# A change to a kernel

A Trainium2 kernel in raw Bass. Each change is traced through the code before it is run; then its result is given, and at the end why.

## The inputs

From the reference program:

~~~python
D_MODEL = 1024
BATCH = 1
SEQ = 256
DEPTH = 2
DEC_BATCH = 8
DEC_SEQ = 8
PAST_LEN = 2048
PAGE_SIZE = 128
D_MIX = D_MODEL
D_A = D_MIX // 2
N_A = 64
H_A = D_A // N_A
D_B = D_MIX - D_A
H_B = 4
DK_B = D_B // H_B
R_W = 64
R_A = 64
R_G = 128
RWKV_COLS = 3 * D_A + R_W + R_A + R_G
MLSTM_COLS = 4 * D_B + 2 * H_B
IN_COLS = RWKV_COLS + MLSTM_COLS
RWKV_SPLITS = [D_A, 2 * D_A, 3 * D_A, 3 * D_A + R_W, 3 * D_A + R_W + R_A]
MLSTM_SPLITS = [2 * D_B, 3 * D_B, 4 * D_B, 4 * D_B + H_B]
CONV_W = 4
CHUNK = 64
D_FF = 2816
ALPHA = (2.0 * DEPTH) ** 0.25
BETA = (8.0 * DEPTH) ** -0.25
LN_EPS = 1e-5
GN_EPS = 64e-5
MH_EPS = 1e-6
kernel_name = 'hymba_rwkv7_mlstm_macaron_deepnorm_step'
~~~

The reference program's inputs, by name, type and shape:

~~~text
x_prompt: float32 [1, 256, 1024]
x_sample: float32 [8, 8, 1024]
state_shift: float32 [2, 8, 1792]
state_wkv: float32 [2, 8, 8, 64, 64]
state_conv: float32 [2, 8, 3, 1024]
state_C: float32 [2, 8, 4, 128, 128]
state_n: float32 [2, 8, 4, 128]
state_m: float32 [2, 8, 4]
ffn1_wg: float32 [2, 1024, 2816]
ffn1_wu: float32 [2, 1024, 2816]
ffn1_wd: float32 [2, 2816, 1024]
ln1_g: float32 [2, 1024]
ln1_b: float32 [2, 1024]
w_in: float32 [2, 1024, 3848]
mu_shift: float32 [2, 1792]
w0: float32 [2, 512]
w2: float32 [2, 64, 512]
a0: float32 [2, 512]
a2: float32 [2, 64, 512]
g2: float32 [2, 128, 512]
k_k: float32 [2, 512]
k_a: float32 [2, 512]
r_k: float32 [2, 8, 64]
gn_g: float32 [2, 512]
gn_b: float32 [2, 512]
conv_w: float32 [2, 4, 1024]
conv_b: float32 [2, 1024]
i_bias: float32 [2, 4]
f_bias: float32 [2, 4]
mh_g: float32 [2, 512]
w_out: float32 [2, 1024, 1024]
ln2_g: float32 [2, 1024]
ln2_b: float32 [2, 1024]
ffn2_wg: float32 [2, 1024, 2816]
ffn2_wu: float32 [2, 1024, 2816]
ffn2_wd: float32 [2, 2816, 1024]
ln3_g: float32 [2, 1024]
ln3_b: float32 [2, 1024]
~~~

## The kernel

This version passes the check below. Parts that the changes do not touch are left out, as marked.

~~~python
import math
from contextlib import ExitStack
import concourse.bass as bass
from concourse import mybir
ALU = mybir.AluOpType
ACT = mybir.ActivationFunctionType
F32 = mybir.dt.float32
F32R = mybir.dt.float32r
AX_X = mybir.AxisListType.X
P = 128
NEG = -1e30
E_HALF = math.exp(-0.5)
class Signal:
    def __init__(self, sem, n, head=0):
        self.sem, self.n, self.head = sem, n, head
    def by(self, L, k):
        return L * self.n + (self.head + k)
def hymba_kernel(nc, I, O):
    DEPTH, DM, FF = I["ffn1_wg"].shape
    TP = I["x_prompt"].shape[1]
    SB, ST, _ = I["x_sample"].shape
    TS = SB * ST
    T = TP + TS
    HA, NA = I["state_wkv"].shape[2:4]
# ... lines 25 to 29 left out
    LN_EPS, GN_EPS, MH_EPS = 1e-5, 64e-5, 1e-6
# ... lines 31 to 34 left out
    CH = 64
    NPC = TP // CH
    NCH = NPC + 1
    NJ = DA // P
    NRW = 3 * NJ + 2
    NQK = 2 * DB // P
    NIN = NQK + 2 * HB + NRW
# ... lines 42 to 50 left out
    RS = 4
# ... lines 52 to 54 left out
    WI = U1 + FFN
    WO = WI + NIN
    U2 = WO + KT
    NPOS = U2 + FFN
    LOOK = 3
# ... lines 60 to 66 left out
    with ExitStack() as ctx:
        def sb(name, shape, dt=F32):
            return ctx.enter_context(nc.sbuf_tensor(name, shape, dt))
        def signal(name, n, head=0):
            return Signal(ctx.enter_context(nc.semaphore(name)), n, head)
# ... lines 72 to 79 left out
            xl = split.enter_context(nc.sbuf_tensor("xl", [P, KT, T], F32R))
        spare = sb("spare", [P, 2 * KT * T])
        z = sb("z", [P, KT, T])
        ident = sb("ident", [P, P])
# ... lines 84 to 98 left out
        V_MU = 0
# ... lines 100 to 138 left out
        gnst = area(3888, 2, NCH * NJ)
# ... lines 140 to 152 left out
        ar = area(5384, NJ, NCH, 2, CH)
# ... lines 154 to 167 left out
        uv = area(16584, NCH, NJ, 2, CH)
# ... lines 169 to 177 left out
        yr = area(7944, NCH, NJ, NA)
        slot = lambda c: (c + 1) % NCH
        state = area(9224, 2, NJ, NA)
        sdec = area(9736, NJ, NA)
        rsb = area(9992, NJ, NA)
        ysq = area(10248, NJ, NA)
# ... lines 184 to 199 left out
        s0 = area(12744, SB, NJ, NA)
# ... lines 201 to 206 left out
        wkv_out = area(5384, SB, NJ, NA)
        pwkv_out = area(7432, NJ, NA)
        ya = area(21064, NJ, T)
        PART = [slice(q * CH, (q + 1) * CH) for q in range(2)]
        bank = [ctx.enter_context(nc.psum_tensor(f"bank{i}", [P, 512], F32)) for i in range(8)]
# ... lines 212 to 289 left out
        hvar_ready = signal("hvar_ready", 2)
        hsd_ready = signal("hsd_ready", 2)
        h_ready = signal("h_ready", 2)
        vmask_ready = signal("vmask_ready", HB)
        left_mm = signal("left_mm", 13)
# ... lines 295 to 301 left out
        NLV = [6] * NPC + [3]
        NSTEP = sum(NLV)
# ... lines 304 to 308 left out
        side_copied = signal("side_copied", 24)
# ... lines 310 to 312 left out
        samples_mm = signal("samples_mm", 4)
# ... lines 314 to 316 left out
        u_mm = signal("u_mm", NPC)
        u_ready = signal("u_ready", 2 * NPC)
        y_mm = signal("y_mm", NPC)
        y_ready = signal("y_ready", NPC)
        rs_ready = signal("rs_ready", 1)
        us_ready = signal("us_ready", 2)
        ys_ready = signal("ys_ready", 1)
        s_mm = signal("s_mm", NPC)
        s_ready = signal("s_ready", NPC)
        memory_terms = signal("memory_terms", NJ)
# ... lines 327 to 333 stand in the diff
        ya_ready = signal("ya_ready", NJ)
        yb_hi = signal("yb_hi", 1)
        yb_split = signal("yb_split", 1)
        ya_hi = signal("ya_hi", NJ)
        ya_split = signal("ya_split", NJ)
# ... lines 339 to 346 left out
        def seqs(ap):
            s = ap.shape
            names = " ".join(f"q{i}" for i in range(len(s) - 1))
            return ap.rearrange(f"{names} (b t) -> {names} b t", t=ST)
# ... lines 351 to 355 left out
        def bcast(ap, dim, n):
            sh = list(ap.shape)
            sh[dim] = n
            return ap.broadcast_to(sh)
# ... lines 360 to 367 left out
        def heads4(b, at=0):
            return b[:, at * NJ * CH:(at + 1) * NJ * CH].rearrange("p (j v) -> p j v", j=NJ)
# ... lines 370 to 485 left out
        LEFT = (("C", 0), ("C", 1), ("C", 2), ("C", 3), ("H", 0), ("H", 1), ("C", 4), ("C", 5), ("C", 6), ("C", 7),
                ("N", 0), ("T", 0), ("H", 2))
        NLEFT = len(LEFT)
        def left_over(pe, L, u):
            kind, i = LEFT[u]
            b = bank[4 + u % 3]
            if u == 0:
                pe.wait_ge(num_ready.sem, num_ready.by(L, NTT))
                pe.wait_ge(inter_read.sem, inter_read.by(L, 1))
            if u >= 3:
                pe.wait_ge(left_done.sem, left_done.by(L, u - 2))
            if kind == "C":
                pe.wait_ge(vmask_ready.sem, vmask_ready.by(L, i // 2 + 1))
                last = pe.matmul(b[:, :], kt[0:TS, 2, i // 2, :], vmask[(i // 2) % 2][:, 4 * (i % 2):4 * (i % 2) + 4, :],
                                 start=True, stop=True)
            elif kind == "H":
                pe.wait_ge(h_ready.sem, h_ready.by(L, 1 if i < 2 else 2))
                rows = TT[i][1]
                for h in range(HB):
                    last = turn(pe, b[:, h * rows:(h + 1) * rows], num[0:rows, i, h, 0:DK])
            elif kind == "N":
                for h in range(HB):
                    last = pe.matmul(b[:, h * SB:(h + 1) * SB], kt[0:TS, 2, h, :], bmask[0:TS, :],
                                     start=True, stop=True)
            else:
                pe.wait_ge(left_done.sem, left_done.by(L, u))
                last = turn(pe, b[0:HB + SB * HB, 0:P], nout[:, :])
            last.then_inc(left_mm.sem, 1)
        VALUES, KEYS, RVS, ENDS, MEMS = 1, 1 + NCH, 1 + 3 * NCH, 4 + 3 * NCH, 5 + 3 * NCH
        NSIDE = MEMS + SB // 2
        SIDE_AT = [*range(KEYS), *range(KEYS + 3, NSIDE + 3)]
        RV = ((0, 1), (2, 3), (NPC,))
        def side(pe, L, k):
            if k == 0:
                pe.wait_ge(kv_ready.sem, kv_ready.by(L, 4))
            else:
                pe.wait_ge(side_copied.sem, side_copied.by(L, k))
# ... lines 523 to 576 left out
        def product(pe, L, n):
            lv, c = LEVELS[n]
            pe.wait_ge(x_copied.sem, x_copied.by(L, max(LEVELS.index((lv - 1, c)) + 1, NCH - 1)))
# ... lines 580 to 598 left out
        def scores_of_chunk(pe, L, c):
# ... lines 600 to 605 left out
            for j in range(NJ):
                for q, part in enumerate(PART):
                    for kind in range(2):
                        mm = pe.matmul(bank[score_bank(c) + q][PART[q ^ kind], j * P:(j + 1) * P],
                                       bk[part, j, c, kind, :], ar[part, j, c, :, :].rearrange("p s t -> p (s t)"),
# ... lines 611 to 614 left out
            return 2 * ((c + 1) % 2)
        def own_part_of_y(pe, out, c):
            for j in range(NJ):
                for q, part in enumerate(PART):
# ... lines 619 to 633 stand in the diff
                for q, part in enumerate(PART):
                    last = pe.matmul(bank[3][PART[1 - q], j * NA:(j + 1) * NA], s0sum[part, j, 0, :],
                                     ident[part, part], start=True, stop=True)
            last.then_inc(samples_mm.sem, 1)
        def samples_u(pe, L):
            pe.wait_ge(rs_ready.sem, rs_ready.by(L, 1))
            for j in range(NJ):
                for q, part in enumerate(PART):
                    last = pe.matmul(bank[3][part, j * NA:(j + 1) * NA], xti(q, NPC, j), rsb_s[PART[1 - q], j, :],
                                     start=True, stop=True)
            last.then_inc(samples_mm.sem, 1)
        def samples_y(pe, L):
            pe.wait_ge(us_ready.sem, us_ready.by(L, 2))
            own_part_of_y(pe, bank[3], NPC)
            for j in range(NJ):
                for part in PART:
# ... lines 650 to 659 stand in the diff
            for b in range(SB):
                for q, part in enumerate(PART):
                    last = pe.matmul(bank[4 + j][part, b * NA:(b + 1) * NA], s0[part, b, j, :],
                                     decay[part, b, j, :], start=False, stop=(b == SB - 1), skip_group_check=True)
            last.then_inc(ss_mm.sem, 1)
        def recurrence(pe, L):
            for c in range(NPC):
                if c == 0:
                    pe.wait_ge(x_copied.sem, x_copied.by(L, NSTEP))
                    pe.wait_ge(side_copied.sem, side_copied.by(L, ENDS))
                    rhs = yr[:, slot(0), :, :]
                else:
                    pe.wait_ge(s_ready.sem, s_ready.by(L, c))
                    for j in range(NJ):
                        for q, part in enumerate(PART):
                            last = pe.matmul(bank[0][PART[1 - q], j * NA:(j + 1) * NA], ar[part, j, c, 0, :],
# ... lines 676 to 686 stand in the diff
                    for q, part in enumerate(PART):
                        last = pe.matmul(bank[1][part, j * NA:(j + 1) * NA], xti(q, c, j), rhs[PART[1 - q], j, :],
# ... lines 689 to 702 stand in the diff
                        last = pe.matmul(bank[0][part, (NJ + j) * NA:(NJ + j + 1) * NA], bkt[c][:, j, q, :],
                                         uv[:, c, j, q, :], start=True, stop=True)
                last.then_inc(s_mm.sem, 1)
                if c:
                    pe.wait_ge(y_ready.sem, y_ready.by(L, c))
                last = own_part_of_y(pe, bank[2], c)
                if c:
                    for j in range(NJ):
                        for part in PART:
# ... lines 712 to 719 stand in the diff
                for j in range(NJ):
                    for c in chunks_:
                        for part in PART:
# ... lines 723 to 734 stand in the diff
            keys_of_tile(pe, L, 1)
            scores_of_chunk(pe, L, 1)
            keys_of_tile(pe, L, 2)
            values_of_tile(pe, L, 0)
# ... lines 739 to 744 left out
            pe.wait_ge(score_ready.sem, score_ready.by(L, 2 * NCH))
            for n in range(NSTEP):
                if n < NCH:
                    first_growth(pe, L, n)
                else:
                    product(pe, L, n)
                    if n > NCH:
                        grow(pe, L, n - 1)
                if n in SIDE_AT:
                    side(pe, L, SIDE_AT.index(n))
                if n in NUM_AT:
                    tile_values(pe, L, NUM_AT.index(n))
                if n in SCORES_AT:
                    tile_scores(pe, L, 1 + SCORES_AT.index(n))
                if n in HEAD_AT:
                    samples_of_head(pe, L, HEAD_AT.index(n))
                for u in range(NLEFT):
                    if LEFT_AT[u] == n:
                        left_over(pe, L, u)
            grow(pe, L, NSTEP - 1)
            recurrence(pe, L)
# ... lines 766 to 772 stand in the diff
            if t == 0:
                act.wait_ge(vec_ready.sem, vec_ready.by(L, 1))
            b, mu = bank[t % RS], vec[:, V_MU + n:V_MU + n + 1]
            act.activation(tails[:, :, n], b[:, TP - 1:T:ST], ACT.Copy)
            act.activation(rm[:, n, 1:TP], b[:, 0:TP - 1], ACT.Identity, scale=mu)
            act.activation(seqs(rm[:, n, TP:T])[:, :, 1:ST], seqs(b[:, TP:T])[:, :, 0:ST - 1], ACT.Identity,
                           scale=mu).then_inc(prev_ready.sem, 1)
        def mlstm_tile_out(act, L, t):
# ... lines 781 to 783 left out
            if kind == "v":
                last = act.activation(mv[:, n, :], b[:, 0:T], ACT.Copy)
            elif kind == "o":
                last = act.activation(og[:, n, :], b[:, 0:T], ACT.Copy)
            else:
                act.activation(pq[n][:, LEAD:S0C], b[:, 0:TP], ACT.Copy)
# ... lines 790 to 793 left out
        def silu_of(act, L, n):
# ... lines 795 to 797 left out
            act.activation(seqs(qk[:, n, TP:T]), hist(c)[:, :, 0:ST], ACT.Silu).then_inc(qk_ready.sem, 1)
        def lora_out(act, L, pair):
            act.wait_ge(lora_mm.sem, lora_mm.by(L, pair + 1))
            for i in range(2):
                j = 2 * pair + i
                act.activation(lw[:, j, :], bank[4 + i][:, 0:T], ACT.Sigmoid, bias=vec[:, V_W0 + j:V_W0 + j + 1])
                last = act.activation(aa[:, j, :], bank[6 + i][:, 0:T], ACT.Sigmoid,
                                      bias=vec[:, V_A0 + j:V_A0 + j + 1])
            last.then_inc(lora_ready.sem, 1)
        def scaled_keys(act, L):
# ... lines 808 to 811 left out
            act.activation(kksq[:, :, :], kk[:, :, :], ACT.Square).then_inc(kk_sq.sem, 1)
# ... lines 813 to 822 left out
        def logarithms(act, L):
            act.drain()
            act.activation(row[:, 2, :], row[:, 2, :], ACT.Ln, bias=ones[0:HB, 0:1]).then_inc(lnf_ready.sem, 1)
# ... lines 826 to 849 left out
        def copy_values(act, L, n):
            rows = TT[n][1]
            act.wait_ge(kv_turned.sem, kv_turned.by(L, NTT + n + 1))
            act.activation(va[0:rows, n, :, 0:DK], bank[(7, 4, 5)[n]][0:rows, :].rearrange("p (h d) -> p h d", h=HB),
                           ACT.Copy).then_inc(kv_ready.sem, 1)
# ... lines 855 to 867 left out
        def copy_nums(act, L, n):
# ... lines 869 to 872 left out
            act.activation(num[0:rows, n, 3, :], bank[5][0:rows, 0:DK + 1], ACT.Copy).then_inc(num_ready.sem, 1)
        def head_roots(act, L, g):
            act.wait_ge(hvar_ready.sem, hvar_ready.by(L, g + 1))
# ... lines 876 to 879 left out
        def copy_side(act, L, k):
# ... lines 881 to 891 left out
            elif k < ENDS:
                chunks_ = RV[k - RVS]
                last = act.activation(yr[:, slot(chunks_[0]):slot(chunks_[-1]) + 1, :, :].rearrange(
                    "p c j v -> p (c j v)"), b[:, 0:len(chunks_) * NJ * NA], ACT.Copy)
            elif k < MEMS:
                for i, (s0_, s1_) in enumerate(END_ROWS):
                    rows = slice(0, (s1_ - s0_) * END_BLOCK)
                    last = act.activation(ctail[rows, i, :], b[rows, i * P:(i + 1) * P], ACT.Copy)
            else:
                i = k - MEMS
                last = act.activation(s0[:, 2 * i:2 * i + 2, :, :].rearrange("p b j v -> p (b j v)"), b[:, :],
                                      ACT.Copy)
            last.then_inc(side_copied.sem, 1)
        def copy_growth(act, L, n):
            lv, c = LEVELS[n]
            act.wait_ge(x_mm.sem, x_mm.by(L, n + 1))
            for q in range(2):
                rows = slice(0, P) if lv < NLV[c] - 1 else PART[1 - q]
# ... lines 910 to 949 stand in the diff
            for n in range(NTT):
                copy_values(act, L, n)
            output_gate(act, L)
            for n in range(NSTEP):
                if n < NCH:
                    copy_growth(act, L, n)
                if n in SIDE_AT:
                    copy_side(act, L, SIDE_AT.index(n))
                if n >= NCH:
                    copy_growth(act, L, n)
                if n in WEIGHTS_AT:
                    tile_weights(act, L, WEIGHTS_AT.index(n))
                if n in NUMS_OUT_AT:
                    copy_nums(act, L, NUMS_OUT_AT.index(n))
                if n in ROOTS_AT:
                    head_roots(act, L, ROOTS_AT.index(n))
            scalar_recurrence(act, L, split_hi)
# ... lines 967 to 977 left out
        def presets(dve, L):
# ... lines 979 to 981 left out
            mu = vec[:, V_MU:V_MU + NRW].rearrange("p (n o) -> p n o", o=1)
# ... lines 983 to 988 left out
        def rwkv_tile_mixed(dve, L, t):
            n = RT[t]
            dve.wait_ge(prev_ready.sem, prev_ready.by(L, t + 1))
            dve.scalar_tensor_tensor(out=rm[:, n, :], in0=bank[t % RS][:, 0:T], scalar=omu[:, n:n + 1],
                                     in1=rm[:, n, :], op0=ALU.mult, op1=ALU.add).then_inc(shift_ready.sem, 1)
# ... lines 994 to 1002 left out
        def gate_sums(dve, L):
# ... lines 1004 to 1031 left out
            stt(out=seqs(row[:, 2, TP:T]), in0=seqs(g_[:, TP:T]), scalar=LOG_KSCALE,
                in1=per_seq(m_[:, TP + ST - 1:T:ST]), op0=ALU.add, op1=ALU.subtract).then_inc(rows_ready.sem, 1)
# ... lines 1034 to 1056 left out
        def decayed_queries(dve, L):
# ... lines 1058 to 1060 left out
            dve.tensor_copy(dlast[:, :, NPC:NPC + SB], e1[:, :, TP + ST - 1:T:ST]).then_inc(dlast_ready.sem, 1)
        def exclusive_sums(dve, L):
            dve.wait_ge(rk_mm.sem, rk_mm.by(L, 1))
            dve.tensor_tensor(e2[:, :, :], cum[:, :, :], lw[:, :, :], ALU.subtract).then_inc(cumx_ready.sem, 1)
# ... lines 1065 to 1181 left out
        def head_spreads(dve, L, g):
# ... lines 1183 to 1185 left out
            if g == 0:
                dve.wait_ge(side_copied.sem, side_copied.by(L, RVS))
# ... lines 1188 to 1195 left out
            dve.tensor_scalar(stat(2), stat(2), MH_EPS, None, ALU.add).then_inc(hvar_ready.sem, 1)
        def head_scaled(dve, L, g):
            rows, tiles, n, stat, heads, wide = head_views(g)
            dve.wait_ge(hsd_ready.sem, hsd_ready.by(L, g + 1))
            dve.reciprocal(stat(3), stat(3))
            dve.drain()
            dve.tensor_tensor(stat(3), stat(3), stat(0), ALU.mult)
            dve.drain()
            dve.tensor_tensor(heads[:, :, 0:DK], heads[:, :, 0:DK], wide(stat(3)), ALU.mult).then_inc(h_ready.sem, 1)
        def left_over_done(dve, L, u):
            kind, i = LEFT[u]
            b = bank[4 + u % 3]
            dve.wait_ge(left_mm.sem, left_mm.by(L, u + 1))
            if kind == "C":
                h, half = i // 2, i % 2
                for k in range(4):
                    s = 4 * half + k
                    at = h * TS + s * ST + ST - 1
                    last = dve.scalar_tensor_tensor(out=C0[:, h, s, :], in0=C0[:, h, s, :], scalar=rexp[:, at:at + 1],
                                                    in1=b[:, k * DK:(k + 1) * DK], op0=ALU.mult, op1=ALU.add)
            elif kind == "H":
                at, rows = TT[i]
                if i == 0:
                    dve.wait_ge(og_ready.sem, og_ready.by(L, 1))
                last = dve.tensor_tensor(og[:, :, at:at + rows], b[:, 0:HB * rows].rearrange("p (h t) -> p h t", h=HB),
                                         og[:, :, at:at + rows], ALU.mult)
            elif kind == "N":
                dve.tensor_copy(nout[:, 0:HB], Caug[:, :, DK])
                nb = nout[:, HB:HB + SB * HB].rearrange("p (b h) -> p b h", b=SB)
                dec = rexp[:, 0:HB * TS].rearrange("p (h b t) -> p b h t", h=HB, t=ST)[:, :, :, ST - 1]
                dve.tensor_tensor(nb, n0[:, :, :], dec, ALU.mult)
                dve.drain()
                last = dve.tensor_tensor(nb, nb, b[:, 0:HB * SB].rearrange("p (h b) -> p b h", h=HB), ALU.add)
            else:
                last = dve.tensor_copy(nrow[:, :], b[0:HB + SB * HB, 0:P])
            last.then_inc(left_done.sem, 1)
        def mix_lo(dve, L, j):
            if j == 0:
                dve.wait_ge(ss_mm.sem, ss_mm.by(L, NJ))
# ... lines 1235 to 1270 stand in the diff
                    last = dve.tensor_copy(state[:, 1, :, :], heads4(bank[0], 1))
                else:
                    last = tt(state[:, (c + 1) % 2, :, :], sdec[:, :, :], heads4(bank[0], 1), ALU.add)
                last.then_inc(s_ready.sem, 1)
                if c + 1 < NPC:
                    dve.drain()
# ... lines 1277 to 1299 stand in the diff
                dve.reciprocal(sd, sd)
                dve.drain()
                ys = yr[:, first:first + n, :, :].rearrange("p c j v -> p (c j) v")
                tt(ys, ys, bcast(sd.rearrange("p (n o) -> p n o", o=1), 2, NA), ALU.mult).then_inc(yn_ready.sem, 1)
            for n in range(LOOK):
                split_lo(WO + n)
            dve.wait_ge(y_back.sem, y_back.by(L, 1))
            stt(out=ya[:, 0, :], in0=bank[0][:, 0:T], scalar=col(V_GG, 0), in1=bonus[:, 0, :], op0=ALU.mult,
                op1=ALU.add)
            for j in range(NJ):
                dve.drain()
                stt(out=ya[:, j, :], in0=ya[:, j, :], scalar=col(V_GB, j), in1=gg[:, j, :], op0=ALU.add,
                    op1=ALU.mult).then_inc(ya_ready.sem, 1)
                if j + 1 < NJ:
                    stt(out=ya[:, j + 1, :], in0=bank[j + 1][:, 0:T], scalar=col(V_GG, j + 1),
                        in1=bonus[:, j + 1, :], op0=ALU.mult, op1=ALU.add)
# ... lines 1316 to 1318 left out
        def vector_mixers(dve, L, split_lo):
# ... lines 1320 to 1334 left out
            for n in range(NCH, NSTEP):
                lv, c = LEVELS[n]
                if n in LOGS_AT:
                    tile_logs(dve, L, LOGS_AT.index(n))
                dve.wait_ge(t1_mm.sem, t1_mm.by(L, n - NCH + 1))
                tt(t1[:, c, :, :], heads4(bank[n % 2]), level_mask(lv), ALU.mult).then_inc(t1_ready.sem, 1)
                if n in PRODUCTS_AT:
                    tile_products(dve, L, PRODUCTS_AT.index(n))
                if n in ADDED_AT:
                    memory_added(dve, L, ADDED_AT.index(n))
                if n in QUERIES_AT:
                    own_queries(dve, L, 2 + QUERIES_AT.index(n))
                if n == INTER_AT:
                    inter_sums(dve, L)
                if n in MEANS_AT:
# ... lines 1350 to 1357 stand in the diff
            vector_recurrence(dve, L, split_lo)
        LOGS_AT = (5, 10, 15)
        PRODUCTS_AT = (6, 11, 16)
        ADDED_AT = (8, 13)
        QUERIES_AT = (18, 19)
# ... lines 1363 to 1369 stand in the diff
            pool.affine_select(out=ident[:, :], in_=ident[:, :], compare_op=ALU.not_equal, fill=1.0, base=0,
                               pattern=[[-1, P]], channel_multiplier=1)
            pool.drain()
            pool.nop().then_inc(ident_ready.sem, 1)
# ... lines 1374 to 1489 left out
        def memory_term(pool, L, j):
            own = bcast(bmask[:, :].rearrange("p (b o) -> p b o", o=1), 2, NA)
            for q in range(2):
                src = bcast(bkt[NPC][:, j, q:q + 1, :], 1, SB)
                last = pool.tensor_tensor(bktm[j][q], src, own, ALU.mult)
            last.then_inc(memory_terms.sem, 1)
        def pool_mixers(pool, L):
# ... lines 1497 to 1535 left out
            for j in range(NJ):
                pool.tensor_tensor(decay[:, :, j, :], bcast(id64[:, :].rearrange("p (o t) -> p o t", o=1), 1, SB),
                                   bcast(dlast[:, j, NPC:NPC + SB].rearrange("p (b o) -> p b o", o=1), 2, NA),
                                   ALU.mult)
            pool.drain()
            pool.wait_ge(side_copied.sem, side_copied.by(L, RVS))
            pool.wait_ge(h_ready.sem, h_ready.by(L, 1))
            masked_values(pool, L, 0)
            pool.wait_ge(num_mm.sem, num_mm.by(L, NTT))
            masked_values(pool, L, 1)
            pool.wait_ge(left_mm.sem, left_mm.by(L, 2))
            masked_values(pool, L, 2)
# ... lines 1548 to 1560 stand in the diff
            dma(lay(O["p_n"]).rearrange("l b h d -> (l b h) d"), nrow[0:HB, :]).then_inc(n_out.sem, 16)
            dma(lay(O["s_n"]).rearrange("l b h d -> (l b h) d"), nrow[HB:HB + SB * HB, :]).then_inc(n_out.sem, 16)
            pool.wait_ge(sw_ready.sem, sw_ready.by(L, NJ + 1))
            carry(pool)
            dma(lay(O["p_wkv"]).rearrange("l b (j q) v k -> (q v) (l b j) k", q=2), pwkv_out[:, :, :]).then_inc(
                wkv_left.sem, 16)
            dma(lay(O["s_wkv"]).rearrange("l b (j q) v k -> (q v) (l b j) k", q=2),
                wkv_out[:, :, :, :].rearrange("p b j k -> p (b j) k")).then_inc(wkv_left.sem, 16)
        def slot_of(L, p):
            return (L * NPOS + p) % RS
        def each(eng, first, count, body):
# ... lines 1572 to 1574 left out
                    for u in range(RS):
                        body(first + u, i)
            else:
                for u in range(RS * turns):
                    body(first + u, 0)
# ... lines 1580 to 1586 stand in the diff
            tok = [I["x_prompt"][0, 0:P, :], I["x_prompt"][0, P:2 * P, :],
                   I["x_sample"].rearrange("b t d -> (b t) d")]
            for n, (_, rows) in enumerate(TT):
                sp.dma_start(xrows[0:rows, n, :], tok[n]).then_inc(rows_in[n].sem, 16)
            for L in range(DEPTH):
                def load(p, i, src):
                    slot = slot_of(L, p)
                    dst = raw[:, slot, :].rearrange("p (k n) -> p k n", n=src.shape[-1])
                    if L or p >= RS:
                        sp.wait_ge(lo_ready.sem, lo_ready.by(L, RS * i + p - RS + 1))
                    sp.dma_start(dst, src).then_inc(raw_in[slot].sem, 16)
# ... lines 1598 to 1618 left out
                sp.wait_ge(lo_ready.sem, lo_ready.by(L, WO))
# ... lines 1620 to 1622 left out
                sp.wait_ge(side_copied.sem, side_copied.by(L, VALUES))
# ... lines 1624 to 1627 left out
                sp.wait_ge(side_copied.sem, side_copied.by(L, MEMS))
# ... lines 1629 to 1633 left out
                for h in range(HB):
                    sp.wait_ge(left_done.sem, left_done.by(L, LEFT.index(("C", 2 * h + 1)) + 1))
# ... lines 1636 to 1652 left out
        def _(pe):
# ... lines 1654 to 1661 left out
            for L in range(DEPTH):
# ... lines 1663 to 1674 left out
                def first_chunks(base, which, outs):
# ... lines 1676 to 1678 left out
                    for k in range(KT + 1):
                        if k < KT:
                            pe.wait_ge(xh_ready.sem, xh_ready.by(L, before + k + 1))
                            for n in range(LOOK):
                                slot = slot_of(L, base + n)
# ... lines 1684 to 1693 left out
                def first_mixes():
                    pe.wait_ge(sw_ready.sem, sw_ready.by(L, NJ))
                    pe.wait_ge(yb_split.sem, yb_split.by(L, 1))
                    order = [*range(NJ, KT), *range(NJ)]
                    for n in range(LOOK):
                        pe.wait_ge(lo_ready.sem, lo_ready.by(L, WO + n + 1))
# ... lines 1700 to 1711 left out
                def ln_sums(which):
                    sums = LN_SUMS[which]
# ... lines 1714 to 1719 left out
                def ffn(base, f, which):
# ... lines 1721 to 1734 left out
                    if f == 0:
                        pe.wait_ge(vrows_in.sem, vrows_in.by(L, 16 * 17))
                        pe.transpose(bank[7][:, 0:NV1], vrow1[0:NV1, :], ident[0:NV1, 0:NV1])
                        pe.transpose(bank[7][:, NV1:NV1 + NV2], vrow2[0:NV2, :],
                                     ident[0:NV2, 0:NV2]).then_inc(vec_turned.sem, 1)
# ... lines 1740 to 1799 left out
                for p in range(WO + LOOK, WO + KT):
                    if p == WO + 3:
                        pe.wait_ge(sw_ready.sem, sw_ready.by(L, NJ + 1))
                    if p - WO >= 4:
                        pe.wait_ge(z_ready.sem, z_ready.by(L, KT + p - WO - 3))
# ... lines 1805 to 1816 left out
        def _(act):
            act.wait_ge(ident_ready.sem, 1)
            act.activation(early, ident[0:1, 0:1], ACT.Copy)
            for L in range(DEPTH):
                def split_hi(p, i=0):
                    slot = slot_of(L, p)
                    act.wait_ge(raw_in[slot].sem, 16 * (i + (L * NPOS + p) // RS + 1))
                    if L or p >= RS:
                        act.wait_ge(used.sem, used.by(L, RS * i + p - RS + 1))
                    act.activation(whi[:, slot, :], raw[:, slot, :], ACT.Copy).then_inc(hi_ready.sem, 1)
                def squares(first, last, which):
                    for o in range(first, last):
                        act.wait_ge(z_ready.sem, z_ready.by(L, which * KT + o + 1))
                        act.activation(sq[:, o, :], z[:, o, :], ACT.Square).then_inc(sq_ready.sem, 1)
                def layer_norm(which):
                    act.activation(early, sq[0:1, 0, 0:1], ACT.Ln)
                    act.wait_ge(stats_ready.sem, stats_ready.by(L, which + 1))
                    act.activation(rstd, LN_SUMS[which][0][:, 0:T], ACT.Square).then_inc(msq_ready.sem, 1)
# ... lines 1835 to 1840 left out
                    for o in range(KT):
                        act.wait_ge(norm_ready.sem, norm_ready.by(L, which * KT + o + 1))
                        if not last_norm:
                            act.activation(xh[:, o, :], z[:, o, :], ACT.Identity,
                                           bias=vec[:, g0 + KT + o:g0 + KT + o + 1]).then_inc(xh_ready.sem, 1)
                    for o in range(KT):
                        act.activation(x[:, o, :], z[:, o, :], ACT.Identity,
                                       bias=vec[:, g0 + KT + o:g0 + KT + o + 1]).then_inc(xf_ready.sem, 1)
                def ffn(base, f, which, follow):
# ... lines 1850 to 1861 left out
                    if f == 0:
                        act.wait_ge(vec_turned.sem, vec_turned.by(L, 1))
                        act.activation(vec[:, :], bank[7][:, 0:NV1 + NV2], ACT.Copy).then_inc(vec_ready.sem, 1)
# ... lines 1865 to 1871 left out
                if L == 0:
                    for k in range(KT):
                        act.wait_ge(x0_ready.sem, k + 1)
                        act.activation(xh[:, k, :], x[:, k, :], ACT.Copy).then_inc(x0_hi.sem, 1)
# ... lines 1876 to 1921 left out
            for n, (_, rows) in enumerate(TT):
                act.wait_ge(end_turned.sem, 2 * n + 2)
                act.activation(xrows[0:rows, n, 4 * P:8 * P], bank[2 * n + 1][0:rows, :], ACT.Copy).then_inc(
                    end_high.sem, 1)
        @block.vector
        def _(dve):
# ... lines 1928 to 1932 left out
            for L in range(DEPTH):
                def split_lo(p, i=0):
                    slot = slot_of(L, p)
                    dve.wait_ge(hi_ready.sem, hi_ready.by(L, RS * i + p + 1))
                    dve.tensor_tensor(wlo[:, slot, :], raw[:, slot, :], whi[:, slot, :].bitcast(F32),
                                      ALU.subtract).then_inc(lo_ready.sem, 1)
                def residual(first, last, which, c, b0, done):
                    dve.wait_ge(xf_ready.sem, xf_ready.by(L, which * KT))
                    for o in range(first, last):
                        dve.wait_ge(used.sem, used.by(L, done(o)))
                        dve.scalar_tensor_tensor(out=z[:, o, :], in0=bank[b0 + (o - first) % 4][:, 0:T], scalar=c,
                                                 in1=x[:, o, :], op0=ALU.mult, op1=ALU.add).then_inc(
                            z_ready.sem, 1)
                def layer_norm(which):
                    eps = LN_EPS / ALPHA ** 2
                    sums = [b[:, 0:T] for b in LN_SUMS[which]]
# ... lines 1949 to 1962 left out
                    def low(o):
                        dve.wait_ge(xh_ready.sem, xh_ready.by(L, which * KT + o + 1))
                        dve.scalar_tensor_tensor(out=xl[:, o, :], in0=z[:, o, :],
                                                 scalar=vec[:, g0 + KT + o:g0 + KT + o + 1],
                                                 in1=xh[:, o, :].bitcast(F32), op0=ALU.add,
                                                 op1=ALU.subtract).then_inc(x_ready.sem, 1)
# ... lines 1969 to 2065 left out
        def _(pool):
            make_identity(pool)
            for k in range(KT):
                pool.wait_ge(x0_hi.sem, k + 1)
                pool.tensor_tensor(xl[:, k, :], x[:, k, :], xh[:, k, :].bitcast(F32), ALU.subtract).then_inc(
                    x0_low.sem, 1)
            for L in range(DEPTH):
                start_layer(pool, L)
                def hidden_lo(f):
                    def one(k, i):
# ... lines 2076 to 2078 left out
                        pool.tensor_tensor(at(hl), hval[:, k % 2, :], at(hh).bitcast(F32), ALU.subtract).then_inc(
# ... lines 2080 to 2127 left out
~~~

## The check

Each version is built for the chip and then run in the instruction-level simulator with its race detector on. The run must end, and the outputs must be finite and agree with the reference within bounds. A version can fail by a data race, a semaphore race, a deadlock, NaN or inf, wrong values, a read of memory that it has not written, or a refusal by the build. The simulator fills memory that was never written with NaN and refuses most reads of bytes that still belong to an earlier tile.

## Change 1, to the kernel above

~~~diff
--- before.py
+++ after.py
@@ -327,7 +327,9 @@
         ss_mm = signal("ss_mm", NJ + 1)
         sw_ready = signal("sw_ready", NJ + 1)
         wkv_left = signal("wkv_left", 32)
-        gvar_ready = signal("gvar_ready", 2)
+        gmean_ready = signal("gmean_ready", NCH)
+        gdev_ready = signal("gdev_ready", NCH)
+        gvar_ready = signal("gvar_ready", NCH)
         gsd_ready = signal("gsd_ready", 2)
         yn_ready = signal("yn_ready", 2)
         y_back = signal("y_back", 1)
@@ -619,15 +621,16 @@
                     last = pe.matmul(out[part, j * NA:(j + 1) * NA], scores[:, c, j, q, 1, :], uv[:, c, j, q, :],
                                      start=(j == 0), stop=False, skip_group_check=True)
             return last
-        def samples_memory_products(pe, L):
-            pe.wait_ge(side_copied.sem, side_copied.by(L, NSIDE))
+        def samples_memory_products(pe, L, j):
+            if j == 0:
+                pe.wait_ge(side_copied.sem, side_copied.by(L, NSIDE))
             sums = bank[3][:, :].rearrange("p (j s t) -> p j s t", j=NJ, s=2)
-            for j in range(NJ):
-                for b in range(SB):
-                    for q, part in enumerate(PART):
-                        last = pe.matmul(sums[part, j, :, b * ST:(b + 1) * ST], s0[part, b, j, :],
-                                         ar[part, j, NPC, :, b * ST:(b + 1) * ST], start=True, stop=True)
-            last.then_inc(samples_mm.sem, 1)
+            for b in range(SB):
+                for q, part in enumerate(PART):
+                    last = pe.matmul(sums[part, j, :, b * ST:(b + 1) * ST], s0[part, b, j, :],
+                                     ar[part, j, NPC, :, b * ST:(b + 1) * ST], start=True, stop=True)
+            if j == NJ - 1:
+                last.then_inc(samples_mm.sem, 1)
         def samples_r(pe, L):
             pe.wait_ge(s0sum_ready.sem, s0sum_ready.by(L, 1))
             for j in range(NJ):
@@ -650,10 +653,12 @@
                     last = pe.matmul(bank[3][part, j * NA:(j + 1) * NA], s0sum[part, j, 1, :], ident[part, part],
                                      start=False, stop=True, skip_group_check=True)
             last.then_inc(samples_mm.sem, 1)
-        def samples_memory_after(pe, L, j):
-            if j == 0:
+        MEMORIES = (1, 3, 2, 0)
+        def samples_memory_after(pe, L, i):
+            j = MEMORIES[i]
+            if i == 0:
                 pe.wait_ge(left_done.sem, left_done.by(L, NLEFT))
-            pe.wait_ge(memory_terms.sem, memory_terms.by(L, j + 1))
+            pe.wait_ge(memory_terms.sem, memory_terms.by(L, i + 1))
             for q, part in enumerate(PART):
                 pe.matmul(bank[4 + j][part, :], uv[:, NPC, j, q, :], bktm[j][q], start=True, stop=False,
                           skip_group_check=True)
@@ -676,11 +681,11 @@
                                              state[part, c % 2, j, :], start=True, stop=True)
                     last.then_inc(r_mm.sem, 1)
                     if c == 1:
-                        samples_memory_products(pe, L)
+                        samples_memory_products(pe, L, 1)
                     if c == 2:
+                        samples_memory_products(pe, L, 3)
+                    if c == 3:
                         samples_u(pe, L)
-                    if c == 3:
-                        samples_memory_after(pe, L, 0)
                     pe.wait_ge(r_ready.sem, r_ready.by(L, c))
                     rhs = rsb[:, :, :]
                 for j in range(NJ):
@@ -689,14 +694,13 @@
                                          start=True, stop=True)
                 last.then_inc(u_mm.sem, 1)
                 if c == 0:
-                    left_over(pe, L, NLEFT - 2)
+                    left_over(pe, L, NLEFT - 1)
                 if c == 1:
+                    samples_memory_products(pe, L, 2)
+                if c == 2:
                     samples_r(pe, L)
-                    left_over(pe, L, NLEFT - 1)
-                if c == 2:
+                if c == 3:
                     samples_y(pe, L)
-                if c == 3:
-                    samples_memory_after(pe, L, 1)
                 pe.wait_ge(u_ready.sem, u_ready.by(L, 2 * c + 2))
                 for j in range(NJ):
                     for q, part in enumerate(PART):
@@ -712,8 +716,10 @@
                             last = pe.matmul(bank[2][part, j * NA:(j + 1) * NA], ar[part, j, c, 1, :],
                                              state[part, c % 2, j, :], start=False, stop=True, skip_group_check=True)
                 last.then_inc(y_mm.sem, 1)
-            samples_memory_after(pe, L, 2)
-            samples_memory_after(pe, L, 3)
+                if c == 0:
+                    samples_memory_products(pe, L, 0)
+            samples_memory_after(pe, L, 0)
+            samples_memory_after(pe, L, 1)
             pe.wait_ge(y_ready.sem, y_ready.by(L, NPC))
             for half, chunks_ in enumerate(((NPC, 0, 1, 2), (3,))):
                 pe.wait_ge(yn_ready.sem, yn_ready.by(L, half + 1))
@@ -723,12 +729,14 @@
                             last = pe.matmul(bank[j][part, c * CH:(c + 1) * CH], yr[part, slot(c), j, :],
                                              ident[part, part], start=True, stop=True)
             last.then_inc(y_back.sem, 1)
+            samples_memory_after(pe, L, 2)
             pe.wait_ge(sw_ready.sem, sw_ready.by(L, 1))
             for j in range(NJ):
                 for part in PART:
-                    last = pe.matmul(bank[4][part, j * NA:(j + 1) * NA], state[part, NPC % 2, j, :],
+                    last = pe.matmul(bank[4 + MEMORIES[0]][part, j * NA:(j + 1) * NA], state[part, NPC % 2, j, :],
                                      ident[part, part], start=True, stop=True)
             last.then_inc(ss_mm.sem, 1)
+            samples_memory_after(pe, L, 3)
         def tensor_mixers(pe, L):
             scores_of_chunk(pe, L, 0)
             keys_of_tile(pe, L, 0)
@@ -766,7 +774,7 @@
         NUM_AT = (7, 12)
         SCORES_AT = (9, 14)
         HEAD_AT = (17, 18, 19, 20)
-        LEFT_AT = (21, 21, 22, 22, 23, 23, 24, 24, 25, 25, 26, NSTEP, NSTEP)
+        LEFT_AT = (21, 21, 22, 22, 23, 23, 24, 24, 25, 25, 25, 26, NSTEP)
         def rwkv_tile_previous(act, L, t):
             n = RT[t]
             act.wait_ge(used.sem, used.by(L, WI + t + 1))
@@ -910,40 +918,62 @@
                 last = act.activation(xx[rows, c, q, :, :].rearrange("p j s -> p (j s)"),
                                       bank[growth_bank(n) + q][rows, 0:NJ * CH], ACT.Copy)
             last.then_inc(x_copied.sem, 1)
+        SPREAD = (0, 1, 2, NPC, 3)
+        def deviations(act, L, i):
+            y = yr[:, slot(SPREAD[i]), :, :]
+            act.wait_ge(gmean_ready.sem, gmean_ready.by(L, i + 1))
+            for j in range(NJ):
+                at = slot(SPREAD[i]) * NJ + j
+                act.activation(y[:, j, :], y[:, j, :], ACT.Identity, bias=gnst[:, 0, at:at + 1])
+            act.drain()
+            if i:
+                act.wait_ge(gvar_ready.sem, gvar_ready.by(L, i))
+            act.activation(ysq[:, :, :], y, ACT.Square).then_inc(gdev_ready.sem, 1)
+        def copy_memory(act, L, i):
+            j = MEMORIES[i]
+            act.wait_ge(ss_mm.sem, ss_mm.by(L, i + 1 if i < 3 else NJ + 1))
+            act.activation(wkv_out[:, :, j, :], bank[4 + j][:, :].rearrange("p (b k) -> p b k", b=SB),
+                           ACT.Copy).then_inc(sw_ready.sem, 1)
         def scalar_recurrence(act, L, split_hi):
             for c in range(NPC):
-                if c == 1:
+                if c == 2:
                     act.wait_ge(samples_mm.sem, samples_mm.by(L, 1))
                     act.activation(s0sum[:, :, :, :].rearrange("p j s t -> p (j s t)"), bank[3][:, :],
                                    ACT.Copy).then_inc(s0sum_ready.sem, 1)
-                act.wait_ge(u_mm.sem, u_mm.by(L, c + 1))
-                act.activation(uv[PART[1], c, :, 1, :], heads4(bank[1])[PART[1]], ACT.Copy).then_inc(u_ready.sem, 1)
-                if c == 2:
+                if c == 3:
                     act.wait_ge(samples_mm.sem, samples_mm.by(L, 3))
                     act.activation(uv[PART[1], NPC, :, 1, :], heads4(bank[3])[PART[1]],
                                    ACT.Copy).then_inc(us_ready.sem, 1)
+                act.wait_ge(u_mm.sem, u_mm.by(L, c + 1))
+                act.activation(uv[PART[1], c, :, 1, :], heads4(bank[1])[PART[1]], ACT.Copy).then_inc(u_ready.sem, 1)
+                if c == 3:
+                    act.wait_ge(samples_mm.sem, samples_mm.by(L, 4))
+                    act.activation(yr[:, slot(NPC), :, :], heads4(bank[3]), ACT.Copy).then_inc(ys_ready.sem, 1)
+                if c:
+                    deviations(act, L, c - 1)
                 act.wait_ge(y_mm.sem, y_mm.by(L, c + 1))
                 act.activation(yr[:, slot(c), :, :], heads4(bank[2]), ACT.Copy).then_inc(y_ready.sem, 1)
-                if c == 2:
-                    act.wait_ge(samples_mm.sem, samples_mm.by(L, 4))
-                    act.activation(yr[:, slot(NPC), :, :], heads4(bank[3]), ACT.Copy).then_inc(ys_ready.sem, 1)
+                if c == 1:
                     act.wait_ge(left_done.sem, left_done.by(L, NLEFT))
                     act.activation(xh[:, NJ:KT, :], og[:, :, :], ACT.Copy).then_inc(yb_hi.sem, 1)
-                    for n in range(LOOK):
-                        split_hi(WO + n)
+            deviations(act, L, 3)
+            deviations(act, L, 4)
             for part in range(2):
                 cols_ = slice(0, NPC * NJ) if part == 0 else slice(NPC * NJ, NCH * NJ)
-                act.wait_ge(gvar_ready.sem, gvar_ready.by(L, part + 1))
+                act.wait_ge(gvar_ready.sem, gvar_ready.by(L, NPC + part))
                 act.activation(gnst[:, 1, cols_], gnst[:, 1, cols_], ACT.Sqrt).then_inc(gsd_ready.sem, 1)
-            for j in range(NJ):
-                act.wait_ge(ss_mm.sem, ss_mm.by(L, j + 1))
-                act.activation(wkv_out[:, :, j, :], bank[4 + j][:, :].rearrange("p (b k) -> p b k", b=SB),
-                               ACT.Copy).then_inc(sw_ready.sem, 1)
-            act.wait_ge(ss_mm.sem, ss_mm.by(L, NJ + 1))
-            act.activation(pwkv_out[:, :, :], heads4(bank[4]), ACT.Copy).then_inc(sw_ready.sem, 1)
+            for n in range(LOOK):
+                split_hi(WO + n)
+                if n < 2:
+                    copy_memory(act, L, n)
+            copy_memory(act, L, 2)
+            act.wait_ge(ss_mm.sem, ss_mm.by(L, NJ))
+            act.activation(pwkv_out[:, :, :], heads4(bank[4 + MEMORIES[0]]), ACT.Copy).then_inc(sw_ready.sem, 1)
             for j in range(NJ):
                 act.wait_ge(ya_ready.sem, ya_ready.by(L, j + 1))
                 act.activation(xh[:, j, :], ya[:, j, :], ACT.Copy).then_inc(ya_hi.sem, 1)
+                if j == 0:
+                    copy_memory(act, L, 3)
         def scalar_mixers(act, L, split_hi):
             for n in range(NTT):
                 copy_keys(act, L, n)
@@ -1235,36 +1265,45 @@
             dve.wait_ge(ya_hi.sem, ya_hi.by(L, j + 1))
             dve.tensor_tensor(xl[:, j, :], ya[:, j, :], xh[:, j, :].bitcast(F32), ALU.subtract).then_inc(
                 ya_split.sem, 1)
-        def head_spread(dve, i):
-            y = yr[:, i, :, :]
-            mu, var_ = (gnst[:, k, i * NJ:(i + 1) * NJ] for k in range(2))
-            dve.tensor_reduce(mu, y, AX_X, ALU.add)
-            dve.drain()
-            dve.tensor_scalar(mu, mu, 1.0 / NA, None, ALU.mult)
-            dve.drain()
-            dve.tensor_tensor(y, y, bcast(mu.rearrange("p (n o) -> p n o", o=1), 2, NA), ALU.subtract)
-            dve.drain()
-            dve.tensor_tensor(ysq[:, :, :], y, y, ALU.mult)
-            dve.drain()
+        def head_sums(dve, L, i):
+            c = slot(SPREAD[i])
+            mu = gnst[:, 0, c * NJ:(c + 1) * NJ]
+            if SPREAD[i] == NPC:
+                dve.wait_ge(ys_ready.sem, ys_ready.by(L, 1))
+            else:
+                dve.wait_ge(y_ready.sem, y_ready.by(L, SPREAD[i] + 1))
+            dve.tensor_reduce(mu, yr[:, c, :, :], AX_X, ALU.add)
+            dve.drain()
+            dve.tensor_scalar(mu, mu, -1.0 / NA, None, ALU.mult).then_inc(gmean_ready.sem, 1)
+        def head_variances(dve, L, i):
+            c = slot(SPREAD[i])
+            var_ = gnst[:, 1, c * NJ:(c + 1) * NJ]
+            dve.wait_ge(gdev_ready.sem, gdev_ready.by(L, i + 1))
             dve.tensor_reduce(var_, ysq[:, :, :], AX_X, ALU.add)
             dve.drain()
-            return dve.tensor_scalar(var_, var_, 1.0 / NA, GN_EPS, ALU.mult, ALU.add)
+            dve.tensor_scalar(var_, var_, 1.0 / NA, GN_EPS, ALU.mult, ALU.add).then_inc(gvar_ready.sem, 1)
         def vector_recurrence(dve, L, split_lo):
             tt, stt = dve.tensor_tensor, dve.scalar_tensor_tensor
             for c in range(NPC):
                 if c:
                     dve.wait_ge(r_mm.sem, r_mm.by(L, c))
                     tt(rsb[:, :, :], heads4(bank[0]), yr[:, slot(c), :, :], ALU.add).then_inc(r_ready.sem, 1)
+                if c == 3:
+                    dve.wait_ge(samples_mm.sem, samples_mm.by(L, 3))
+                    dve.tensor_copy(uv[PART[0], NPC, :, 0, :], heads4(bank[3])[PART[0]]).then_inc(us_ready.sem, 1)
+                if c == 2:
+                    head_sums(dve, L, 1)
                 dve.wait_ge(u_mm.sem, u_mm.by(L, c + 1))
                 dve.tensor_copy(uv[PART[0], c, :, 0, :], heads4(bank[1])[PART[0]]).then_inc(u_ready.sem, 1)
+                if c == 0:
+                    left_over_done(dve, L, NLEFT - 1)
+                if c == 1:
+                    head_sums(dve, L, 0)
                 if c == 2:
-                    dve.wait_ge(samples_mm.sem, samples_mm.by(L, 3))
-                    dve.tensor_copy(uv[PART[0], NPC, :, 0, :], heads4(bank[3])[PART[0]]).then_inc(us_ready.sem, 1)
-                    dve.wait_ge(y_ready.sem, y_ready.by(L, 2))
-                    head_spread(dve, slot(1))
+                    head_variances(dve, L, 0)
                 if c == 3:
-                    dve.wait_ge(ys_ready.sem, ys_ready.by(L, 1))
-                    head_spread(dve, slot(NPC))
+                    head_sums(dve, L, 2)
+                    head_variances(dve, L, 1)
                 dve.wait_ge(s_mm.sem, s_mm.by(L, c + 1))
                 if c == 0:
                     dve.wait_ge(ends_left.sem, ends_left.by(L, 48))
@@ -1277,23 +1316,17 @@
                     tt(sdec[:, :, :], state[:, (c + 1) % 2, :, :],
                        bcast(dlast[:, :, c + 1:c + 2], 2, NA), ALU.mult)
                     dve.drain()
-                if c == 0:
-                    left_over_done(dve, L, NLEFT - 2)
-                    head_scaled(dve, L, 1)
-                if c == 1:
-                    left_over_done(dve, L, NLEFT - 1)
-                    dve.wait_ge(y_ready.sem, y_ready.by(L, 1))
-                    head_spread(dve, slot(0))
+                if c == 2:
                     dve.wait_ge(samples_mm.sem, samples_mm.by(L, 2))
                     tt(rsb_s[:, :, :], heads4(bank[3]), yr[:, slot(NPC), :, :], ALU.add).then_inc(rs_ready.sem, 1)
-                if c == 2:
                     dve.wait_ge(yb_hi.sem, yb_hi.by(L, 1))
                     tt(xl[:, NJ:KT, :], og[:, :, :], xh[:, NJ:KT, :].bitcast(F32), ALU.subtract).then_inc(
                         yb_split.sem, 1)
-            dve.wait_ge(y_ready.sem, y_ready.by(L, 3))
-            head_spread(dve, slot(2)).then_inc(gvar_ready.sem, 1)
-            dve.wait_ge(y_ready.sem, y_ready.by(L, NPC))
-            head_spread(dve, slot(3)).then_inc(gvar_ready.sem, 1)
+            head_sums(dve, L, 3)
+            head_variances(dve, L, 2)
+            head_sums(dve, L, 4)
+            head_variances(dve, L, 3)
+            head_variances(dve, L, 4)
             for part, (first, n) in enumerate(((0, NPC), (NPC, 1))):
                 dve.wait_ge(gsd_ready.sem, gsd_ready.by(L, part + 1))
                 sd = gnst[:, 1, first * NJ:(first + n) * NJ]
@@ -1350,8 +1383,8 @@
                     head_means(dve, L, MEANS_AT.index(n))
                 if n in SPREADS_AT:
                     head_spreads(dve, L, SPREADS_AT.index(n))
-                if n == SCALED_AT:
-                    head_scaled(dve, L, 0)
+                if n in SCALED_AT:
+                    head_scaled(dve, L, SCALED_AT.index(n))
                 for u in range(NLEFT):
                     if LEFT_AT[u] == n:
                         left_over_done(dve, L, u)
@@ -1363,7 +1396,7 @@
         INTER_AT = 17
         MEANS_AT = (17, 24)
         SPREADS_AT = (18, 25)
-        SCALED_AT = 20
+        SCALED_AT = (20, 26)
         def make_identity(pool):
             pool.memset(ident[:, :], 0.0)
             pool.drain()
@@ -1548,13 +1581,14 @@
             pool.wait_ge(left_mm.sem, left_mm.by(L, 4))
             masked_values(pool, L, 3)
             pool.drain()
+            pool.wait_ge(side_copied.sem, side_copied.by(L, MEMS))
+            memory_term(pool, L, 1)
+            pool.wait_ge(left_mm.sem, left_mm.by(L, 10))
+            memory_term(pool, L, 3)
+            pool.wait_ge(hvar_ready.sem, hvar_ready.by(L, 2))
+            memory_term(pool, L, 2)
             pool.wait_ge(x_copied.sem, x_copied.by(L, NSTEP))
             memory_term(pool, L, 0)
-            memory_term(pool, L, 1)
-            pool.wait_ge(h_ready.sem, h_ready.by(L, 2))
-            memory_term(pool, L, 2)
-            pool.wait_ge(left_mm.sem, left_mm.by(L, 10))
-            memory_term(pool, L, 3)
             pool.wait_ge(left_done.sem, left_done.by(L, NLEFT - 1))
             carry(pool)
             dma(lay(O["p_C"]).rearrange("l b h d e -> d (l b h) e"), Caug[:, :, 0:DK]).then_inc(n_out.sem, 16)
@@ -1580,7 +1614,7 @@
             for u in range(RS * turns, count):
                 body(first + u, 0)
         LN_SUMS = [(bank[4], bank[5]), (bank[0], bank[1]), (bank[4], bank[5])]
-        WO_BANKS = (5, 6, 7, 4)
+        WO_BANKS = (4, 6, 7, 5)
         GROUP = (4, KT - 1, 4)
         @block.sync
         def _(sp):
~~~

### Trace

1. Hunks in order.
- Signals: `gmean_ready`, `gdev_ready` new with NCH=5; `gvar_ready` goes from 2 to 5.
- `samples_memory_products` is split per j (bank 3, `samples_mm`).
- `MEMORIES = (1, 3, 2, 0)` reorders `samples_memory_after` (banks 5, 7, 6, 4; `memory_terms`).
- `recurrence`: moved calls, and the state turn goes to bank 5.
- Tail: memories 2 and 3 now follow `y_back`.
- `LEFT_AT`: u=10 at 25, u=11 at 26.
- ACT: `deviations`, `copy_memory`, new `sw_ready` order.
- DVE: `head_sums`, `head_variances`, moved sample steps.
- `SCALED_AT = (20, 26)`.
- Pool: `memory_term` order 1, 3, 2, 0 with new waits.
- `WO_BANKS` from (5,6,7,4) to (4,6,7,5).

2. Is the `side_copied` wait first? NPC=4, so j=0 runs at the end of c=0, j=1 after the r product of c=1, j=2 after the u product of c=1, and j=3 after the r product of c=2. The call with j=0 holds `side_copied.by(L, NSIDE)` and is the earliest. NSIDE is 20+4=24, and SIDE_AT has 6+18=24 entries. The increment sits on j=3, the last issued, and matmuls complete in program order. `samples_mm` 1 therefore means the whole of bank 3.

3. Sample chain. `samples_mm` 1 comes at PE c=2; ACT c=2 copies `s0sum`; `samples_r` at c=2 gives 2; DVE at the end of c=2 gives `rs_ready`; `samples_u` at c=3 gives 3. DVE first gives `r_ready` 3, then waits for 3 and copies its half; ACT waits for 3 and copies the other; `us_ready` is 2 and `samples_y` gives 4. ACT then rewrites `yr[slot(NPC)]`, which DVE read before `rs_ready`. The chain reaches ACT through `samples_mm`. There is no cycle here.

4. Left-overs. At n=26 DVE publishes `t1_ready` before `head_scaled(1)`, so PE can reach the last grow even if ACT takes the second root after `copy_growth(26)`. ROOTS_AT is left out. Left-over 11 needs `left_done` 11, which DVE gives at n=25. Left-over 12 is ("H", 2); it waits for `h_ready` 2 from n=26 and uses bank 4+12%3=4. DVE closes it at c=0. ACT's c=1 wait for `left_done` 13 is met, and DVE's `yb_hi` wait at c=2 follows it.

5. Group norm, first trip. DVE c=1 waits for `y_ready` 1 and writes minus the mean to `gnst` slot 1; ACT `deviations(0)` waits for `gmean_ready` 1, adds it as a `[P,1]` bias, drains, and squares into `ysq`. The ScalarE formula func(scale*in+bias) makes the sign right. DVE c=2 `head_variances(0)` waits for `gdev_ready` 1. Middle: ACT `deviations(2)` at c=3 waits for `gmean_ready` 3 and `gvar_ready` 2, both from DVE c=3 ahead of `s_mm` 4. ACT's earlier wait for `samples_mm` 4 needs only steps that DVE issues before them.

6. Last trips: `head_sums(3)` needs `ys_ready`, given at ACT c=3. `head_sums(4)` needs `y_ready` 4, given after `deviations(2)`. `deviations(4)` needs `gvar_ready` 4, from `head_variances(3)`. Is `ysq` overwritten early? `gvar_ready.by(L, i)` stands before each square after the first, so its reader is done. Roots wait for 4 and 5: SPREAD's first four fill slots 1, 2, 3, 0, exactly columns 0:16. Normalisation starts after the root. That part is sound.

7. Memory terms. Index i waits for `memory_terms` i+1; Pool issues 1, 3, 2, 0, matching MEMORIES. The addresses of `bktm` are left out, so whether the earlier waits cover its old contents cannot be settled. `wkv_out` spans 5384 to 7432, over `ar`; its first write waits for `ss_mm` 1, after every read of `ar` on PE, so it is closed. PE's memory 2 and 3 now run beside DVE's `ya` writes (21064 to 22344). `s0` ends at 14792 and `uv` at 19144, both clear of it; the places of `decay` and `bktm` are not shown.

8. Values of `ss_mm`: memory 0 (bank 5) 1, memory 1 (bank 7) 2, memory 2 (bank 6) 3, state turn (bank 5) 4, memory 3 (bank 4) 5. The state turn waits for `sw_ready` 1, so bank 5 was emptied first. ACT waits for 1, 2, 3, then NJ=4 for `pwkv_out`, then NJ+1=5 for memory 3. These agree.

9. Values of `sw_ready` on ACT: bank 5 gives 1, bank 7 gives 2, bank 6 gives 3, `pwkv_out` from bank 5 gives 4, and `copy_memory(act, L, 3)` from bank 4 gives 5. That last one comes after `ya_ready` 1 and the `ya_hi` copy of j=0. Who takes these banks next? `first_mixes` has `pe.wait_ge(sw_ready.sem, sw_ready.by(L, NJ))`, so it starts at 4. It handles LOOK=3 outputs; the fourth, p=WO+3, waits for `sw_ready.by(L, NJ + 1)`.

10. Do the new WO_BANKS fit? In the old code, 4 released banks 5, 6, 7 and 5 released bank 4, matching (5,6,7,4). Now 4 releases 5, 6, 7 again, and bank 4 is released only by 5. The new tuple gives outputs 0 to 2 banks 4, 6, 7, and leaves bank 5 for the output that waits for 5. Output 0 writes bank 4 after `sw_ready` 4 while ACT's read of memory j=0 is pending.

11. Does another printed wait order them? `first_mixes` waits for `yb_split` (DVE c=2) and `lo_ready` WO+1 to WO+3, which follow `split_hi`, ahead of `copy_memory(3)` on ACT. `order` puts the yb rows k=4..7 first, so the first matmul needs no `ya_hi`. Even `ya_hi` 1 is incremented by the instruction in front of the bank 4 copy, so it would not show that copy done. PE reaches `first_mixes` after issuing memory 3, and nothing makes it wait for ACT's read. The matmul indexing of WO_BANKS (lines 1700 to 1711) is left out, but the old pairing with the two waits fixes its meaning.

12. Effect: PE writes bank 4 on the same quadrants while ACT may read it. The PSUM page calls this a collision, and an early write would also put mix sums into `s_wkv`. Deadlock is not seen: ACT's wait for `ss_mm` 5 is met by PE before `first_mixes`.

13. Weighing: the unordered bank 4 pair occurs in every layer on every schedule and is reported ahead of any comparison of values. The unseen `bktm` overlaps are only possible faults. The forecast is a data race on PSUM bank 4 between the first output mix and the copy of memory 3.

Verdict before the run: it fails with a data race (chance of passing: 10 in 100).

### Result

The version failed with a data race.

~~~text
RaceCondition: Single-core race (core 0)
WRITE(xl) without proper synchronization with prior op READ(spare) which is PE instruction #3740, but this WRITE is only synchronized with PE instructions through #3739.
Prior Instruction I-4376 :  PE Matmult wait:S[memory_terms]>=4 out=[dt.float32@bank4_set:[[512, 64], [1, 512]]] in=[dt.float32@spare_set+2560:[[5120, 128], [128, 8], [1, 64]], dt.float32@scratch_set+18632:[[27840, 128], [1, 64]]] start_tensor_calc=True stop_tensor_calc=False tile_size=(128, 64) tile_position=(0, 0) 
Current Instruction I-12607 : DVE TensorTensor wait:S[ya_hi]>=1 out=[dt.float32r@xl_set:[[2560, 128], [1, 320]]] in=[dt.float32@scratch_set+21064:[[27840, 128], [1, 320]], dt.float32@xh_set:[[2560, 128], [1, 320]]] op=AluOpType.subtract  update:S[ya_split]++1
  F
~~~

## Trying a fix

The PE matmul I-4376 waits for `memory_terms` 4 and reads `uv` at 16584 + 4*512 = 18632 and `bktm[0][0]` at spare+2560: it opens memory index 3, j=0. The DVE subtract I-12607 is `mix_lo` with j=0; `xl` likely lies over the second half of `spare`. `mix_lo` waits for `ss_mm` NJ = 4. That count formerly covered all four memories; the moved `samples_memory_after(pe, L, 3)` now follows the state turn, so 4 stops at the turn, PE #3739. The repair needs count 5 there, which also covers `bktm[0][1]`. The same slip stands in `WO_BANKS`: `sw_ready` 4 frees banks 5, 6 and 7, only 5 frees bank 4, yet output 0 likely takes bank 4. Restoring (5, 6, 7, 4) matches both waits and keeps the early start of `first_mixes`.

~~~diff
--- before.py
+++ after.py
@@ -1262,5 +1262,5 @@
         def mix_lo(dve, L, j):
             if j == 0:
-                dve.wait_ge(ss_mm.sem, ss_mm.by(L, NJ))
+                dve.wait_ge(ss_mm.sem, ss_mm.by(L, NJ + 1))
             dve.wait_ge(ya_hi.sem, ya_hi.by(L, j + 1))
             dve.tensor_tensor(xl[:, j, :], ya[:, j, :], xh[:, j, :].bitcast(F32), ALU.subtract).then_inc(
@@ -1615,5 +1615,5 @@
                 body(first + u, 0)
         LN_SUMS = [(bank[4], bank[5]), (bank[0], bank[1]), (bank[4], bank[5])]
-        WO_BANKS = (4, 6, 7, 5)
+        WO_BANKS = (5, 6, 7, 4)
         GROUP = (4, KT - 1, 4)
         @block.sync
~~~

`ss_mm` 5 comes from the last matmul of memory 3, so the `xl` write follows every `bktm` read. PE reaches it needing only `sw_ready` 1, which ACT gives before any `ya_hi`, so no cycle appears. The restored tuple leaves bank 4 to the output that waits for `sw_ready` 5. The remaining risk is an overlap of the unprinted places of `decay` and `bktm` with the earlier writes of `ya` or with `xh`, whose writes do not wait for memory 3. Chance of passing: 77 in 100.

The patched version passed the check.

The pass bears out the `xl` repair, a cure that gives up running that split beside memory 3; it was not run on a chip. No run tested the `WO_BANKS` line alone, and that part guessed at left-out indexing. "needing only `sw_ready` 1" is false: PE also waits for `yn_ready` 2 and `memory_terms` 4. DVE gives the first ahead of `mix_lo` and Pool gives the second without waiting for it, so the finding of no cycle stands. "`xh`, whose writes do not wait" is too wide: of the copies of `ya` into `xh`, only that for j=0 does not wait; the others follow ACT's wait for `ss_mm` 5.

## Why change 1 failed

Where the increments come in a fixed order, as those of `ss_mm` do from PE's matmuls, a counting wait covers the increments up to its number, whatever instruction now gives them. Before the change the four memories gave 1 to 4, so DVE's wait for `NJ` followed the last `bktm` read. `ya_hi` 1 covered the memories too, because ACT waited for `ss_mm` 5 before it. Now ACT has waited only up to `ss_mm` 4 when it gives `ya_hi` 1, so neither of DVE's two waits covers memory 3. The Trainium skill's page "Trainium Architecture — The Big Picture" says that engines are ordered only by semaphores, so a chip could feed split `ya` data into `s_wkv`.

The trace in hindsight. The verdict of a data race was right. Its cause was not the reported one: step 13 chose PSUM bank 4, while the message names `xl` over `spare`.

Step 8 recounted `ss_mm` correctly but checked only ACT's waits and missed DVE's printed wait for 4 in `mix_lo`.

Step 13 is false where it expects bank 4 to be the pair reported, and where it calls the `bktm` overlaps "only possible faults".

Step 7 rested on the left-out `bktm` addresses, and steps 10 and 11 on the left-out `WO_BANKS` indexing. Step 13's "in every layer on every schedule" is therefore unsupported.

The bank 4 doubt stays likely and unsettled. The patched version restores the old tuple together with the new wait, so its pass does not tell whether that pair was a fault.

To carry over. When a change reorders the increments of a counting semaphore, list every wait on it on every engine, unchanged ones included, and recompute which event each number now stands for. Here an unedited wait for `NJ` stopped covering the last reader of reused SBUF.
